# A change to a kernel

A Trainium2 kernel in Tile. Each change is traced through the code before it is run; then its result is given, and at the end why.

## The inputs

From the reference program:

~~~python
D_MODEL = 1024
BATCH = 1
SEQ = 2048
DEPTH = 2
DEC_BATCH = 8
DEC_SEQ = 1
PAST_LEN = 2048
PAGE_SIZE = 128
N_A_LAYERS = DEPTH // 2
N_B_LAYERS = DEPTH - N_A_LAYERS
E_A = D_MODEL
GROUP_CH = 16
N_GROUPS = E_A // GROUP_CH
P_STATE = 64
N_HEADS = 16
HEAD_DIM = D_MODEL // N_HEADS
E_B = N_HEADS * HEAD_DIM
Q_BLOCK = 128
SB_BIAS_INIT = -7.0
EPS = 1e-6
kernel_name = 'yoco_s5_stickbreak_decoder_step'
F32 = jnp.float32
~~~

The reference program's inputs, by name, type and shape:

~~~text
x_prompt: float32 [1, 2048, 1024]
x_sample: float32 [8, 1, 1024]
c_prompt: float32 [1, 1024]
c_sample: float32 [8, 1024]
state_ssm_re: float32 [1, 8, 64, 64]
state_ssm_im: float32 [1, 8, 64, 64]
cache_k: float32 [160, 128, 16, 64]
cache_v: float32 [160, 128, 16, 64]
page_table: int32 [8, 16]
g_pre_a: float32 [1, 1024]
g_post_a: float32 [1, 1024]
w_mod_a: float32 [1, 1024, 3072]
b_mod_a: float32 [1, 3072]
w_in_a: float32 [1, 1024, 2048]
lam_re: float32 [1, 64, 64]
lam_im: float32 [1, 64, 64]
log_dt: float32 [1, 64]
bmat_re: float32 [1, 64, 64, 16]
bmat_im: float32 [1, 64, 64, 16]
cmat_re: float32 [1, 64, 16, 64]
cmat_im: float32 [1, 64, 16, 64]
d_skip: float32 [1, 1024]
w_glu: float32 [1, 1024, 1024]
b_glu: float32 [1, 1024]
w_out_a: float32 [1, 1024, 1024]
g_kv: float32 [1024]
w_mod_kv: float32 [1024, 2048]
b_mod_kv: float32 [2048]
w_kv: float32 [1024, 2048]
g_pre_b: float32 [1, 1024]
g_post_b: float32 [1, 1024]
w_mod_b: float32 [1, 1024, 3072]
b_mod_b: float32 [1, 3072]
w_in_b: float32 [1, 1024, 2048]
sb_bias: float32 [1, 16]
w_out_b: float32 [1, 1024, 1024]
~~~

## The kernel

This version passes the check below. Parts that the changes do not touch are left out, as marked.

~~~python
from contextlib import ExitStack
import numpy as np
import concourse.bass as bass
import concourse.tile as tile
from concourse import mybir
FT = mybir.dt.float32
FR = mybir.dt.float32r
BF = mybir.dt.bfloat16
I32 = mybir.dt.int32
AF = mybir.ActivationFunctionType
OP = mybir.AluOpType
PSUM = bass.MemoryType.PSUM
DRAM = bass.MemoryType.DRAM
D = 1024
SEQ = 2048
NS = 8
NG = 64
GC = 16
PS = 64
NH = 16
HD = 64
PG = 128
NPG = 16
KT = 8
NGP = NG // 2
# ... lines 26 to 31 left out
class Kern:
    def __init__(self, tc, ins, outs, scr):
        self.tc, self.nc, self.I, self.O, self.scr = tc, tc.nc, ins, outs, scr
    def mm(self, out, lhsT, rhs, start, stop):
        self.nc.tensor.matmul(out, lhsT, rhs, start=start, stop=stop, skip_group_check=True)
    def tr(self, out, in_):
        n = in_.shape[0]
        b = in_.start_partition()
        self.nc.tensor.transpose(out, in_, self.idf[b:b + n, b:b + n])
    def rsqrt(self, pool, ss, n, m, tag):
# ... lines 42 to 47 left out
        for _ in range(3):
            nc.vector.scalar_tensor_tensor(t, y, -0.5, y, OP.mult, OP.mult)
            nc.vector.tensor_tensor(t, t, v, OP.mult)
            nc.vector.scalar_tensor_tensor(y, t, 1.5, y, OP.add, OP.mult)
        return y
    def pool(self, ctx, name, bufs=1, side="left"):
        return ctx.enter_context(self.tc.tile_pool(name=name, bufs=bufs, side=side, reuse_waits="tile"))
    def run(self, stop=99):
        with ExitStack() as ctx:
            self.ctx = ctx
            tc = self.tc
            self.cp = ctx.enter_context(tc.tile_pool(name="cp", bufs=1))
            with tc.tile_pool(name="ps", bufs=2, space=PSUM) as self.ps:
                self.nC = 2
                self.consts()
                self.rp = ctx.enter_context(tc.tile_pool(name="rp", bufs=3))
# ... lines 64 to 68 left out
                    self.phase_a2()
                    if stop <= 2:
                        return
                    self.phase_b1()
            if stop <= 3:
                return
# ... lines 75 to 80 stand in the diff
                if stop <= 4:
                    return
                self.phase_b3()
    def consts(self):
        nc, cp = self.nc, self.cp
# ... lines 86 to 89 left out
        sel = cp.tile([128, 32], FT, name="sel")
        sel2 = cp.tile([128, 32], FT, name="sel2")
        nc.vector.tensor_add(sel, self.idf[:, 0:32], self.idf[:, 32:64])
        nc.vector.tensor_add(sel2, self.idf[:, 64:96], self.idf[:, 96:128])
        nc.vector.tensor_add(sel, sel, sel2)
        self.sel = sel
        self.sel4 = cp.tile([128, 4], FT, name="sel4")
        nc.vector.tensor_reduce(self.sel4, self.idf.rearrange("p (a b) -> p a b", a=4), axis=mybir.AxisListType.X, op=OP.add)
# ... lines 98 to 103 left out
        self.zero = cp.tile([128, 1], FT, name="zero")
        nc.vector.memset(self.zero, 0.0)
        self.one = cp.tile([128, 1], FT, name="one")
        nc.vector.memset(self.one, 1.0)
    def psA(self):
        return self.ps.tile([128, 512], FT, tag="A", name="psA")
    def psB(self):
        return self.ps.tile([128, 2, 512], FT, tag="B", name="psB")
    def psC(self):
        return self.ps.tile([128, 512], FT, tag="C", name="psC", bufs=self.nC)
    def psZ(self):
        return self.ps.tile([128, 512], FT, tag="Z", name="psZ", bufs=3)
# ... lines 116 to 129 left out
    def silu_c(self, pool):
# ... lines 131 to 134 left out
        sg = pool.tile([72, 128], FT, name="csig")
        nc.scalar.activation(sg, c, AF.Tanh, scale=0.5)
# ... lines 137 to 143 left out
    def mod_wide(self, pool, w, c0, width, kparts):
# ... lines 145 to 148 left out
        for q in range(kparts):
            wt = pool.tile([128, step, width], FT, tag="mw", name="mw", bufs=4)
            nc.sync.dma_start(wt, dram(w, q * step * 128 * ncols + c0, [[ncols, 128], [128 * ncols, step], [1, width]]))
            for s in range(step):
                k = q * step + s
                g = k % 4
                self.mm(p[32 * g:32 * g + 32, :], self.cT[:, k, :], wt[:, s, :], k < 4, k >= 4)
        m = pool.tile([128, width], FT, tag="msb", name="msb")
        nc.scalar.activation(m, p, AF.Copy)
        nf = width // 128
        p = self.psC()
        for f in range(nf):
            self.mm(p[:, f * 9:(f + 1) * 9], m[:, f * 128:(f + 1) * 128], self.sel[:, 0:9], True, True)
        return p[:, :9 * nf].rearrange("p (f n) -> p f n", n=9)
    def mod_finish(self, p, dst, f0, nf, b_mod, g, one):
        nc = self.nc
        d = dst[:, f0:f0 + nf, :]
        sh = [128, nf, 9]
        nc.vector.tensor_add(d, p, self.vT[:, b_mod + f0:b_mod + f0 + nf, None].to_broadcast(sh))
        if g is not None:
            gg = self.vT[:, g + f0:g + f0 + nf, None].to_broadcast(sh)
            nc.vector.scalar_tensor_tensor(d, d, one, gg, OP.add, OP.mult)
    def mod_tiles(self, kind, n):
        return [self.cp.tile([128, KT, 9], FT, name=f"mod_{kind}{i}") for i in range(n)]
    def mods_later(self, pool, todo):
        nc = self.nc
        jobs = [(j, f) for j in todo for f in range(KT)]
        def load(j, f):
            w, c0 = j[0], j[1]
            ncols = w.shape[-1]
            ts = []
            for q in range(2):
                t = pool.tile([128, 4, 128], FT, tag="mw", name="mw", bufs=3)
# ... lines 182 to 188 stand in the diff
                nxt = load(*jobs[i + 1])
            p = self.psC()[:, :128]
# ... lines 191 to 210 stand in the diff
        n = [0]
        def t(shape=(128, NGP), dt=FT):
            n[0] += 1
            return pool.tile(list(shape), dt, name=f"s5t{n[0]}", tag=f"s5t{n[0]}")
        lam = t((96, 128))
# ... lines 216 to 219 left out
        V.tensor_copy(lam[64:96].rearrange("p (a b) -> p a b", a=2), ldt[:, :, None].to_broadcast([32, 2, 64]))
        p = self.psB()[:, 0]
        self.tr(p[:, :96], lam)
# ... lines 223 to 226 left out
        def rnd(x, scale):
            k = t()
            V.tensor_scalar(k, x, scale, MAGIC, OP.mult, OP.add)
            V.tensor_scalar(k, k, MAGIC, None, OP.subtract)
            return k
        def expf(x):
# ... lines 233 to 235 left out
            V.scalar_tensor_tensor(r, k, -0.693359375, xc, OP.mult, OP.add)
            V.scalar_tensor_tensor(r, k, 2.12194440e-4, r, OP.mult, OP.add)
# ... lines 238 to 264 left out
        f4, q4, f2, odd, sg, d1, d2 = t(), t(), t(), t(), t(), t(), t()
# ... lines 266 to 277 left out
        W = t((128, 2, NGP))
# ... lines 279 to 310 left out
        def raw(src):
            st = pool.tile([32, 2048], FT, tag="s5raw", name="s5raw", bufs=2)
            nc.scalar.dma_start(st, dram(src, 0, [[2048, 32], [1, 2048]]))
            return st
        for ri, nm in enumerate(("cmat_re", "cmat_im")):
            st = pool.tile([32, 16, 2, 64], FT, tag="s5raw", name="s5raw", bufs=2)
# ... lines 317 to 323 left out
        for ri, nm in enumerate(("bmat_re", "bmat_im")):
            st = raw(I[nm]).rearrange("q (m c) -> q c m", c=16)
# ... lines 326 to 384 left out
        self.h0S = self.s5c.tile([128, NS, NG], FT, name="h0S")
        p = self.psB()[:, 0]
        for a in range(4):
            st = pool.tile([128, 128], FT, tag="s5h", name="s5h", bufs=2)
# ... lines 389 to 396 left out
        for g2 in range(2):
# ... lines 398 to 404 left out
    def s5_prep(self, gp):
        nc, sp = self.nc, self.sp
        V, G = nc.vector, nc.gpsimd
# ... lines 408 to 412 left out
        B = P[:, 18:50].rearrange("p (r c) -> p r c", r=2)
# ... lines 414 to 418 left out
        V.tensor_mul(u1, B[:, :, None, :].to_broadcast(sh), apr[:, None, 0:8, None].to_broadcast(sh))
        V.tensor_mul(u2, B[:, ::-1][:, :, None, :].to_broadcast(sh), api[:, None, 0:8, None].to_broadcast(sh))
        G.tensor_sub(EP[:, 0], u1[:, 0], u2[:, 0])
        G.tensor_add(EP[:, 1], u1[:, 1], u2[:, 1])
# ... lines 423 to 425 left out
        V.tensor_mul(x1, w[:, :, None, :].to_broadcast(sh), vr[:, None, :, None].to_broadcast(sh))
        V.tensor_mul(x2, w[:, ::-1][:, :, None, :].to_broadcast(sh), vi[:, None, :, None].to_broadcast(sh))
        G.tensor_sub(tab[:, 0], x1[:, 0], x2[:, 0])
        G.tensor_add(tab[:, 1], x1[:, 1], x2[:, 1])
# ... lines 430 to 432 left out
        V.tensor_mul(t1, C[:, :, None, :].to_broadcast(sh), apr[:, None, :, None].to_broadcast(sh))
        V.tensor_mul(t2, C[:, ::-1][:, :, None, :].to_broadcast(sh), api[:, None, :, None].to_broadcast(sh))
        for g2 in range(2):
            s = slice(g2 * 64, g2 * 64 + 64)
            G.tensor_add(F9[0:64, g2], t1[s, 0], t2[s, 0])
            G.tensor_sub(F9[64:128, g2], t1[s, 1], t2[s, 1])
        return gp, P, EP, tab, F9
    def s5_first(self, gp, P, EP, tab, F9):
        nc, sp = self.nc, self.sp
# ... lines 442 to 448 stand in the diff
        nc.sync.dma_start(U[0:16, :, 264:272], us)
        wE = tile_([128, 2, 128], "wE", 2)
        p = self.psC()
        for ri in range(2):
            self.tr(p[:, ri * 128:(ri + 1) * 128], EP[:, ri].rearrange("p j c -> p (j c)"))
        nc.scalar.activation(wE, p[:, :256].rearrange("p (r m) -> p r m", r=2), AF.Copy)
        p = self.psC()
        for g2 in range(2):
            self.mm(p[g2 * 32:g2 * 32 + 32, :128], P[:, 148 + g2 * 16:180 + g2 * 16], F9[:, g2, 0:8, :], True, True)
        kt = tile_([64, 128], "kt")
        nc.scalar.activation(kt, p[:64, :128], AF.Copy)
        V.scalar_tensor_tensor(kt[:, 0:16], self.dmask, self.dcol[:, gp:gp + 1], p[:64, 0:16], OP.mult, OP.add)
        T = tile_([128, 2, 128], "T", 2)
        for g2 in range(2):
            g = 2 * gp + g2
            nc.sync.dma_start(dram(self.kpad, g * 3840 + 112, [[240, 16], [1, 128]]), kt[g2 * 32:g2 * 32 + 16])
        for g2 in range(2):
            g = 2 * gp + g2
            nc.sync.dma_start(T[:, g2], dram(self.kpad, g * 3840, [[16, 8], [240, 16], [1, 128]]))
        tabf = tab.rearrange("p r a b -> p r (a b)")
        e = self.psB()
        for ri in range(2):
            for g2 in range(2):
                self.mm(e[g2 * 64:g2 * 64 + 64, ri, :272], wE[:, ri, g2 * 64:g2 * 64 + 64], U[:, g2], True, True)
        nc.scalar.activation(self.esamp[:, :, gp, :], e[:, :, 264:272], AF.Copy)
        c_ = tabf[:, 0:1].to_broadcast([128, 2, 256])
        s_ = tabf[:, 1:2].to_broadcast([128, 2, 256])
# ... lines 476 to 478 left out
        G.tensor_add(d[:, 0], A[:, 0], Bt[:, 0])
        G.tensor_sub(d[:, 1], A[:, 1], Bt[:, 1])
        sg = tile_([128, 2, 256], "A", 2)
        r8 = P[:, 146:147].to_broadcast([128, 256])
        for ri in range(2):
            V.tensor_tensor_scan(sg[:, ri], r8, d[:, ri], 0.0, OP.mult, OP.add)
        A2, B2 = tile_([128, 2, 256], "B", 2), tile_([128, 2, 256], "d")
# ... lines 486 to 497 stand in the diff
        return gp, T, U, F9, S
    def s5_second(self, gp, T, U, F9, S):
        nc, sp = self.nc, self.sp
        yg = sp.tile([128, 2, 272], FT, tag="yg", name="yg", bufs=2)
        for g2 in range(2):
            g = 2 * gp + g2
            y = self.psC()[:, :272]
            self.mm(y, T[:, g2], U[:, g2], True, False)
            self.mm(y, F9[:, g2, 1:9, :], S[:, g2], False, True)
            nc.scalar.activation(yg[:, g2], y, AF.Gelu_apprx_tanh)
            nc.sync.dma_start(dram(self.ygT, g * 16 * NC1, [[256, 8], [NC1, 16], [1, 256]]), yg[:, g2, 0:256])
        nc.sync.dma_start(dram(self.ygT, gp * 32 * NC1 + SEQ, [[NC1, 16], [16 * NC1, 2], [1, 8]]),
                          yg[0:16, :, 256:264])
    def s5_states(self, pool):
        nc, O = self.nc, self.O
        p = self.psC()
        self.tr(p[:64, :128], self.fin.rearrange("p r q -> p (r q)"))
# ... lines 515 to 519 left out
        for ri, nm in enumerate(("state_ssm_re", "state_ssm_im")):
            st = pool.tile([128, 2, 128], FT, tag="sst", name="s5h")
            nc.sync.dma_start(st, dram(self.I[nm], 0, [[128, 128], [16384, 2], [1, 128]]))
            p = self.psC()
# ... lines 524 to 530 left out
        for ri, nm in enumerate(("s_ssm_re", "s_ssm_im")):
# ... lines 532 to 538 left out
            st = pool.tile([128, 2, 128], FT, tag="sst", name="sst")
            nc.scalar.activation(st, p[:, :256].rearrange("p (a b) -> p a b", a=2), AF.Copy)
            nc.sync.dma_start(dram(O[nm], 0, [[128, 128], [16384, 2], [1, 128]]), st)
    def split_w(self, pool, w, ncols, c0, width):
        nc = self.nc
        hi = pool.tile([128, KT, width], FR, tag="wh", name="wh", bufs=2)
        lo = pool.tile([128, KT, width], FR, tag="wl", name="wl", bufs=2)
        for q in range(2):
            raw = self.rp.tile([128, 4, width], FT, tag="wraw", name="wraw")
# ... lines 548 to 559 left out
    def x_block(self, xp, cb):
        nc, I = self.nc, self.I
        xt = []
# ... lines 563 to 574 left out
    def h_block(self, xp, cb, xt, sc, sh):
        nc = self.nc
        hi, lo = self.h[cb]
# ... lines 578 to 588 left out
    def phase_a1(self):
# ... lines 590 to 596 left out
        with ExitStack() as c1:
# ... lines 598 to 604 left out
            W = lambda slot: self.split_w(wp, I["w_in_a"], 2 * D, slot * 128, 128)
            with ExitStack() as c2:
                early = self.pool(c2, "early")
                xp = self.pool(c2, "xp", side="right")
                sc, sh = self.mod_tiles("a", 2)
                with ExitStack() as c3:
# ... lines 611 to 614 left out
                    for f in range(2):
                        self.mod_finish(self.mod_wide(mp, I["w_mod_a"], f * 512, 512, 4), sh, f * 4, 4, b, None, 0)
                        self.mod_finish(self.mod_wide(mp, I["w_mod_a"], D + f * 512, 512, 4), sc, f * 4, 4, b + 8, g, 1.0)
                        if f == 0:
                            xt = self.x_block(xp, 0)
                            w = [W(0), W(1)]
                self.h_block(xp, 0, xt, sc, sh)
                with ExitStack() as c3:
                    xq = self.pool(c3, "xq", side="right")
                    xt = self.x_block(xq, 1)
# ... lines 625 to 629 left out
            with ExitStack() as c2:
                xp = self.pool(c2, "xp2", side="right")
# ... lines 632 to 646 left out
        for c0, n in (((0, 512),) if cb < 3 else ((0, 256), (256, 264))):
# ... lines 648 to 663 left out
    def linears(self, wp, ep, w):
        I = self.I
        W = lambda slot: self.split_w(wp, I["w_in_a"], 2 * D, slot * 128, 128)
# ... lines 667 to 670 left out
        units = self.s5_units()
        gp = 0
# ... lines 673 to 680 left out
        for _ in units:
            pass
    def s5_units(self):
        a = self.s5_prep(0)
        prev = None
        for gp in range(NGP):
            nxt = self.s5_prep(gp + 1) if gp + 1 < NGP else None
# ... lines 688 to 693 left out
    def linears_tail(self, wp, ep):
        I = self.I
# ... lines 696 to 700 left out
    def sample_cols(self, pool, xs, sc, sh, hhi, hlo, cols, extra=None):
# ... lines 702 to 710 left out
        for s_, b_, hi, lo in ([(sc, sh, hhi, hlo)] + ([extra] if extra else [])):
# ... lines 712 to 716 left out
    def stage_w(self, slot, w, ncols, c0):
# ... lines 718 to 722 left out
        self.W[slot] = his, los
        def load():
            for k in range(KT):
                for a in range(2):
                    raw = self.rp.tile([128, 512], FT, tag="wraw", name="wraw")
                    nc.sync.dma_start(raw, dram(w, k * 128 * ncols + c0 + a * 512, [[ncols, 128], [1, 512]]))
                    s = slice(a * 512, a * 512 + 512)
                    nc.scalar.activation(his[k][:, s], raw, AF.Copy)
                    (nc.gpsimd if k % 2 else nc.vector).tensor_sub(los[k][:, s], raw, his[k][:, s].bitcast(FT))
                    yield
        return load()
    def load_w(self, *a):
        for _ in self.stage_w(*a):
            pass
    def fm_r(self, out, whi, wlo, c, hhi, hlo):
        n = 3 * KT
        i = 0
        for k in range(KT):
            for a, b in ((whi, hhi), (whi, hlo), (wlo, hhi)):
                self.mm(out, a[k][:, c], b[:, k], i == 0, i == n - 1)
                i += 1
    def tm_r(self, out, M, hhi, hlo, cols, whi, wlo):
        n = 3 * KT
        i = 0
        for k in range(KT):
            for a, b in ((hhi, whi), (hhi, wlo), (hlo, whi)):
                for h in range(2):
                    self.mm(out[h][:M], a[:, k, cols], b[k][:, h * 512:h * 512 + 512], i == 0, i == n - 1)
                i += 1
    def out_proj(self, xpool, M, yhi, ylo, cols, whi, wlo, x_src, G, dst):
        nc = self.nc
        if self.nC == 2:
# ... lines 755 to 761 stand in the diff
        ss = xpool.tile([128, 2], FT, tag="ss", name="ss")[:M]
        for h in range(2):
            jk = xpool.tile([128, 512], BF, tag="jk", name="jk")[:M]
            nc.scalar.activation(jk, p[h][:M], AF.Square, accum_out=ss[:, h:h + 1])
        nc.vector.tensor_add(ss[:, 0:1], ss[:, 0:1], ss[:, 1:2])
        rs = self.rsqrt(xpool, ss[:, 0:1], M, 1, "rs")
        for h in range(2):
            c = slice(h * 512, h * 512 + 512)
            xo = xpool.tile([128, 512], FT, tag="xo", name="xo")[:M]
            nc.vector.scalar_tensor_tensor(xo, p[h][:M], rs, G[:M, c], OP.mult, OP.mult)
            (nc.vector if h else nc.gpsimd).tensor_add(x[:, c], x[:, c], xo)
        nc.sync.dma_start(dst, x)
    def phase_a2(self):
        nc, tc, I = self.nc, self.tc, self.I
        self.W = {}
        with ExitStack() as c2:
            xp = self.pool(c2, "a2x", side="right")
            yp = self.pool(c2, "a2y", side="right")
            gp = self.pool(c2, "a2g", side="right")
            rp = self.pool(c2, "a2r", side="right")
# ... lines 782 to 785 left out
            mods = self.mods_later(rp, [
                (wa, 2 * D, ga, o["b_mod_a"] + 16, o["g_post_a"], 0.0, self.gD[0]),
                (wb, 0, self.mb[1], o["b_mod_b"], None, 0.0, None),
                (wb, D, self.mb[0], o["b_mod_b"] + 8, o["g_pre_b"], 1.0, None),
                (wk, 0, self.mkv[1], o["b_mod_kv"], None, 0.0, None),
                (wk, D, self.mkv[0], o["b_mod_kv"] + 8, o["g_kv"], 1.0, None),
                (wb, 2 * D, gb, o["b_mod_b"] + 16, o["g_post_b"], 0.0, self.gD[1])])
# ... lines 793 to 798 stand in the diff
            def gate_in(H, jj):
                n = 264 if (H, jj) == (0, 0) else 256
                hi = gp.tile([128, KT, 264], FR, tag="ghi", name="ghi")
                lo = gp.tile([128, KT, 264], FR, tag="glo", name="glo")
                ts = []
                for k in range(KT):
                    t = gp.tile([128, 264], FT, tag="yg", name="yg", bufs=8)
                    self.load_cols(t, self.ygT, k, H, jj)
                    nc.scalar.activation(hi[:, k, :n], t[:, :n], AF.Copy)
                    nc.vector.tensor_sub(lo[:, k, :n], t[:, :n], hi[:, k, :n].bitcast(FT))
                    ts.append(t)
                return hi, lo, ts
            todo = [(H, jj) for H in range(2) for jj in range(4)]
            g = gate_in(0, 0)
            self.load_w("w1", I["w_out_a"], D, 0)
            for c, (H, jj) in enumerate(todo):
                n = 264 if c == 0 else 256
                yhi = yp.tile([128, KT, 264], FR, tag="yhi", name="yhi")
                ylo = yp.tile([128, KT, 264], FR, tag="ylo", name="ylo")
                hi, lo, ts = g
                for f in range(KT):
                    z = yp.tile([128, 264], FT, tag="z", name="z", bufs=2)
                    self.load_cols(z, self.zT, f, H, jj)
                    p = self.psA()[:, :n]
                    self.fm_r(p, *self.W["w0"], slice(f * 128, f * 128 + 128), hi[:, :, :n], lo[:, :, :n])
                    sg = yp.tile([128, 264], FT, tag="sg", name="sg")[:, :n]
                    nc.scalar.activation(sg, p, AF.Sigmoid, bias=self.vT[:, bg + f:bg + f + 1])
# ... lines 826 to 835 left out
                for q in range(2):
                    off = (H * 1024 + 2 * jj + q) * D
                    rows = [[8 * D, 128], [1, D]]
                    self.out_proj(xp, 128, yhi, ylo, slice(q * 128, q * 128 + 128), *self.W["w1"],
                                  dram(I["x_prompt"], off, rows), Ga, dram(self.x1, off, rows))
                if c == 0:
                    gs = xp.tile([128, D], FT, tag="x", name="gsr", bufs=2)[:8]
                    nc.sync.dma_start(gs, self.gD[0, 1:9])
                    self.out_proj(xp, 8, yhi, ylo, slice(256, 264), *self.W["w1"],
                                  I["x_sample"].rearrange("a b d -> (a b) d"), gs, self.x1[SEQ:NC1])
            assert next(mods, None) is None
# ... lines 847 to 852 left out
    def norm_rows(self, xp, t):
        nc = self.nc
        xt = []
        ss = xp.tile([128, 2], FT, tag="ss", name="ss")
        for i in range(2):
            x = xp.tile([128, D], FT, tag="x", name="x", bufs=2)
            nc.sync.dma_start(x, self.x1[t * 256 + i * 128:t * 256 + i * 128 + 128])
            nc.scalar.activation(self.psB(), x.rearrange("p (h n) -> p h n", h=2), AF.Square, accum_out=ss[:, i:i + 1])
            xt.append(x)
        rs = self.rsqrt(xp, ss, 128, 2, "rs")
        for i in range(2):
            nc.vector.tensor_scalar(xt[i], xt[i], rs[:, i:i + 1], None, OP.mult)
        return xt
# ... lines 866 to 872 stand in the diff
                for i in range(2):
                    self.tr(p[:, i * 128:i * 128 + 128], xt[i][:, k * 128:(k + 1) * 128])
                h = xp.tile([128, 256], FT, tag="h", name="h", bufs=2)
                nc.scalar.activation(h, p[:, :256], AF.Identity, scale=sc[:, k, 0:1], bias=sh[:, k, 0:1])
# ... lines 877 to 887 stand in the diff
        self.kT = self.scr("kT", [2, D, SEQ])
        self.qT = self.scr("qT", [2, D, SEQ])
# ... lines 890 to 928 stand in the diff
                for i in range(2):
                    self.tr(p[:, i * 128:i * 128 + 128], kf[:, i * 128:i * 128 + 128])
                pk = op.tile([128, 2, 128], FT, tag="pk", name="pk")
                nc.scalar.activation(pk, p[:, :256].rearrange("p (i f) -> p i f", i=2), AF.Copy)
                nc.sync.dma_start(dram(O["p_k"], t * 256 * D + f * 128, [[D, 128], [128 * D, 2], [1, 128]]), pk)
            late = []
            def k_block(f, t, n, h):
                p = fm_block(f, n, h, self.W["w0"])
                kf = op.tile([128, 264], FT, tag="kf", name="kf")
                nc.scalar.activation(kf[:, :n], p, AF.Copy)
                o = op.tile([128, 2, 256], FR, tag="kq", name="kq")
# ... lines 940 to 946 stand in the diff
                late.append((f, t, kf))
            def v_block(i, t, h):
                M = 128 if i < 2 else 8
                p = self.psB()
                self.tm_r([p[:, 0], p[:, 1]], M, *h, slice(i * 128, i * 128 + M), *self.W["w1"])
                for a in range(2):
# ... lines 953 to 955 left out
                    else:
                        nc.scalar.activation(v, p[:M, a], AF.Copy)
                    dst = dram(O["p_v"], (t * 256 + i * 128) * D + a * 512, [[D, 128], [1, 512]]) if i < 2 else \
                        dram(O["s_v"], a * 512, [[D, 8], [1, 512]])
                    nc.sync.dma_start(dst, v)
            def sample_rows(dst):
                for half in range(2):
                    ps = self.psC()
                    for fi in range(4):
                        self.tr(ps[:8, fi * 128:fi * 128 + 128], scol[:, half * 4 + fi])
# ... lines 966 to 1011 stand in the diff
            for _ in units:
                pass
    def sample_setup(self):
        nc, I, cp = self.nc, self.I, self.cp
        self.pt = cp.tile([1, NS * NPG], I32, name="pt")
        nc.sync.dma_start(self.pt, dram(I["page_table"], 0, [[NS * NPG, 1], [1, NS * NPG]]))
        self.page_dmas = []
        self.npages = I["cache_k"].shape[0]
        self.sbias = cp.tile([128, NH], FT, name="sbias")
        nc.sync.dma_start(self.sbias, dram(I["sb_bias"], 0, [[0, 128], [1, NH]]))
        self.scolb = cp.tile([128, 1], FT, name="scolb")
        nc.sync.dma_start(self.scolb, dram(I["sb_bias"], 0, [[0, 8], [1, 16], [1, 1]]))
        self.wsD = self.scr("wsD", [NS, 128, NPG * NH])
    def page(self, dst, cache, s, pg, c0, width):
        nc = self.nc
        ld, (r,) = nc.values_load_multi_w_load_instructions(
            self.pt[:, s * NPG + pg:s * NPG + pg + 1], engines=[mybir.EngineType.SP], min_val=0, max_val=self.npages - 1)
        if len(self.page_dmas) >= 8:
            info = mybir.DependencyInfo(mybir.DependencyClass.NoSync, mybir.DependencyReason.SCHED_ONLY)
            for i in ld:
                self.tc.add_manual_dep(i.ins, self.page_dmas[-8], info, reason="registers")
        d = nc.sync.dma_start(dst, cache[bass.ds(r, 1)].rearrange("a p h d -> (a p) (h d)")[:, c0:c0 + width])
# ... lines 1034 to 1039 stand in the diff
                qb = sp.tile([128, 512], FT, tag="qb", name="qb")
                nc.sync.dma_start(qb, dram(self.qs, s * D + a * 512, [[0, 128], [1, 512]]))
                for pg in range(NPG):
                    kp = sp.tile([128, 512], FT, tag="kp", name="kp", bufs=2)
                    self.page(kp, I["cache_k"], s, pg, a * 512, 512)
# ... lines 1045 to 1084 stand in the diff
            W = sp.tile([128, 4, NPG * NH + 16], FT, tag="W", name="W")
            nc.gpsimd.memset(W[:, :, NPG * NH:], 0.0)
            nc.sync.dma_start(W[:, :, :NPG * NH], dram(self.wsD, r * 4 * 128 * 256, [[256, 128], [128 * 256, 4], [1, 256]]))
            for half in range(2):
                zb = sp.tile([128, 4, 4], FT, tag="zbs", name="zbs")
                nc.sync.dma_start(zb, dram(self.zbT, half * 512 * NC1 + SEQ + r * 4, [[NC1, 128], [128 * NC1, 4], [1, 4]]))
                p = self.psA()
                for pg in range(NPG):
                    for s in range(4):
                        vp = sp.tile([128, 512], FT, tag="vp", name="vp", bufs=4)
                        self.page(vp, I["cache_v"], r * 4 + s, pg, half * 512, 512)
                        self.mm(p[s * 32:s * 32 + 32], W[:, s, pg * 16:pg * 16 + 32], vp, pg == 0, pg == NPG - 1)
                        if s % 2:
                            yield
                m = self.rp.tile([128, 8, HD], FT, tag="wraw", name="m")
                nc.vector.tensor_mul(m, p.rearrange("p (h d) -> p h d", h=8),
                                     self.sel[:, half * 8:half * 8 + 8, None].to_broadcast([128, 8, HD]))
                mf = m.rearrange("p h d -> p (h d)")
                p = self.psC()
                for k in range(4):
                    self.mm(p[:, k * 4:k * 4 + 4], mf[:, k * 128:k * 128 + 128], self.sel4, True, True)
                ys = sp.tile([128, 2, 16], FR, tag="ys", name="ys")
# ... lines 1107 to 1113 left out
    def phase_b2(self, lp):
        nc, tc, I, O = self.nc, self.tc, self.I, self.O
        self.yT = self.scr("yT", [2, D, NC1])
        with ExitStack() as c:
            sp = self.pool(c, "b2s", side="right")
# ... lines 1119 to 1127 left out
                t = lp.tile([128, 8, 128], FT, tag="V", name="V", bufs=3)
# ... lines 1129 to 1138 left out
            def front(u):
                hp, m, half, h, par, n = u
# ... lines 1141 to 1144 left out
                bias = self.sbias[:, h:h + 1]
                if par is None:
                    for a in range(2):
                        q = slice(a * 128, a * 128 + 128)
                        L = n if a else n - 128
                        z = self.psZ()
                        zz = z[:, :n]
                        self.mm(zz, qq[:, q], x[:, :n], True, False)
                        self.mm(zz, ql[:, q], x[:64, :n], False, False)
                        self.mm(zz[:, L - 128:n], self.idb, self.msk[:, :n - L + 128], False, True)
                        nc.scalar.activation(s[:, a * 512:a * 512 + n], zz, AF.Sigmoid, scale=0.125, bias=bias)
# ... lines 1156 to 1159 left out
                    (nc.gpsimd if TP else nc.vector).tensor_scalar(v3(cc, 0), s3, -1.0, 1.0, OP.mult, OP.add)
                    rev = cc[:, 0:N][:, ::-1]
                    nc.vector.tensor_tensor_scan(rev, rev, self.bnd[m % 4][:, ::-1], 1.0, OP.mult, OP.add)
                    nc.vector.tensor_mul(s3, s3, v3(cc, 1))
                    for a in range(2):
                        carry[h, a] = cc[:, a * (n + 1):a * (n + 1) + 1]
# ... lines 1166 to 1173 stand in the diff
                    self.mm(z, ql[:, q], x[:64, b:b + w], False, not last)
                    if last:
                        self.mm(z[:, w - 128:w], self.idb, self.msk[:, :128], False, True)
                    nc.scalar.activation(s[:, b:b + w], z, AF.Sigmoid, scale=0.125, bias=bias)
                ENG_T(nc, self, cc, s, z, n, h)
# ... lines 1179 to 1186 left out
                nc.vector.tensor_tensor_scan(rev, rev, self.zero.to_broadcast([128, n]), init, OP.mult, OP.add)
# ... lines 1188 to 1190 left out
            def back(u, s):
                hp, m, half, h, par, n = u
                if not par:
                    wT[h] = ap.tile([128, 8, 256], FT, tag="wT", name="wT", bufs=4)
                for a in ((0, 1) if par is None else (par,)):
                    nn = n - 128 if par is None and a == 0 else n
                    so = 512 * a if par is None else 0
                    for b in range(0, nn // 128, 4):
                        nb = min(4, nn // 128 - b)
                        p = self.psC()
# ... lines 1201 to 1209 left out
            def vals(u, wt):
                hp, m, half, h, par, n = u
# ... lines 1212 to 1217 left out
                for kt in range(nk):
                    c0 = 128 if kt == nk - 1 and (half or m < 4) else 0
# ... lines 1220 to 1222 left out
                if half == 0:
# ... lines 1224 to 1229 left out
                    nc.sync.dma_start(dram(self.yT, hp * 128 * NC1 + m * 256, [[NC1, 128], [D * NC1, 2], [1, 256]]), y.bitcast(FT))
# ... lines 1231 to 1236 left out
            carry, wT, o_, late = {}, {}, [None], []
            us = []
            for hp in range(NH // 2):
                for m in range(8):
                    for half in ((1, 0) if m >= 4 else (0,)):
                        for h in (2 * hp, 2 * hp + 1):
                            for par in ((None,) if half == m // 4 and m % 4 < 2 else range(2)):
                                us.append((hp, m, half, h, par, min((2 * m + (par is None or par) + 1) * 128 - half * 1024, 1024)))
# ... lines 1245 to 1248 left out
            for i, u in enumerate(us):
                hp, m, half, h, par, n = u
                if i % NU == 0:
                    load_x(hp, 1)
                if i % NU == 28 and hp < 7:
                    load_x(hp + 1, 0)
                if not par and h % 2 == 0 and half == (1 if m >= 4 else 0) and (hp, m) != (7, 7):
                    load_q(*((hp, m + 1) if m < 7 else (hp + 1, 0)))
# ... lines 1257 to 1263 stand in the diff
            for x in pend:
                back(*x)
            late.pop()()
            for g in (samples, wload):
                for _ in g:
                    pass
    def phase_b3(self):
        nc, tc, I, O = self.nc, self.tc, self.I, self.O
        with ExitStack() as c:
            xp = self.pool(c, "b3x", side="right")
            yp = self.pool(c, "b3y", 2, side="right")
            Gb = xp.tile([128, D], FT, name="Gb")
            nc.sync.dma_start(Gb, dram(self.gD, 9 * D, [[0, 128], [1, D]]))
            ow = self.W["w0"]
            for t in range(8):
                n = 264 if t == 7 else 256
                y = [yp.tile([128, KT, 264], FR, tag=g, name=g) for g in ("yhi", "ylo")]
                for a in range(2):
                    nc.sync.dma_start(y[a].bitcast(FT)[:, :, :n], dram(self.yT, a * D * NC1 + t * 256, [[NC1, 128], [128 * NC1, KT], [1, n]]))
                for i in range(2):
                    off = (t * 256 + i * 128) * D
                    rows = [[D, 128], [1, D]]
                    self.out_proj(xp, 128, y[0], y[1], slice(i * 128, i * 128 + 128), ow[0], ow[1],
                                  dram(self.x1, off, rows), Gb, dram(O["y_prompt"], off, rows))
                if t == 7:
                    gs = xp.tile([128, D], FT, tag="x", name="gsr", bufs=2)
# ... lines 1290 to 1324 left out
~~~

## The check

Each version is built for the chip and then run in the instruction-level simulator with its race detector on. The run must end, and the outputs must be finite and agree with the reference within bounds. A version can fail by a data race, a semaphore race, a deadlock, NaN or inf, wrong values, a read of memory that it has not written, or a refusal by the build. The simulator fills memory that was never written with NaN and refuses most reads of bytes that still belong to an earlier tile. Tile gives a tile its slot at its first write; tiles of one tag take their slots in the order in which the code first writes them, while other ready work may be reordered; a deadlock over slots is found when the kernel is built.

## Change 1, to the kernel above

~~~diff
--- before.py
+++ after.py
@@ -75,6 +75,7 @@
             with ExitStack() as c:
                 self.ps = c.enter_context(tc.tile_pool(name="ps2", bufs=2, space=PSUM, reuse_waits="tile"))
                 self.nC = 3
+                self.turn = 0
                 lp = self.pool(c, "b2l")
                 self.wr = self.pool(c, "wr2")
                 self.phase_b2(lp)
@@ -182,7 +183,20 @@
                 nc.sync.dma_start(t, dram(w, q * 512 * ncols + c0 + f * 128, [[ncols, 128], [128 * ncols, 4], [1, 128]]))
                 ts.append(t)
             return ts
+        def finish(m, j, f):
+            p = self.psC()[:, :9]
+            self.mm(p, m, self.sel[:, 0:9], True, True)
+            w, c0, dst, b, g, one, gd = j
+            self.mod_finish(p[:, None, :], dst, f, 1, b, g, one)
+            if gd is not None and f % 4 == 3:
+                p = self.psC()
+                for q in range(4):
+                    self.tr(p[:9, q * 128:q * 128 + 128], dst[:, f - 3 + q])
+                r = self.rp.tile([128, 512], FT, tag="wraw", name="mrow")[:9]
+                nc.vector.tensor_copy(r, p[:9])
+                nc.sync.dma_start(gd[:, (f - 3) * 128:(f + 1) * 128], r)
         nxt = load(*jobs[0])
+        late = None
         for i, (j, f) in enumerate(jobs):
             cur = nxt
             if i + 1 < len(jobs):
@@ -191,20 +205,14 @@
             for k in range(KT):
                 g = k % 4
                 self.mm(p[32 * g:32 * g + 32, :], self.cT[:, k, :], cur[k // 4][:, g, :], k < 4, k >= 4)
-            m = pool.tile([128, 128], FT, tag="msb", name="msb")
+            m = pool.tile([128, 128], FT, tag="msb", name="msb", bufs=2)
             nc.scalar.activation(m, p, AF.Copy)
-            p = self.psC()[:, :9]
-            self.mm(p, m, self.sel[:, 0:9], True, True)
-            w, c0, dst, b, g, one, gd = j
-            self.mod_finish(p[:, None, :], dst, f, 1, b, g, one)
-            if gd is not None and f % 4 == 3:
-                p = self.psC()
-                for q in range(4):
-                    self.tr(p[:9, q * 128:q * 128 + 128], dst[:, f - 3 + q])
-                r = pool.tile([128, 512], FT, tag="mrow", name="mrow")[:9]
-                nc.vector.tensor_copy(r, p[:9])
-                nc.sync.dma_start(gd[:, (f - 3) * 128:(f + 1) * 128], r)
+            if late:
+                finish(*late)
+            late = (m, j, f)
             yield
+        finish(*late)
+        yield
     def s5_params(self, pool):
         nc, I, cp = self.nc, self.I, self.cp
         V = nc.vector
@@ -442,7 +450,7 @@
         V, G = nc.vector, nc.gpsimd
         tile_ = lambda shape, tag, bufs=1, dt=FT: sp.tile(shape, dt, tag=tag, name=tag, bufs=bufs)
         U = tile_([128, 2, 272], "U", 2)
-        G.memset(U[:, :, 256:272], 0.0)
+        V.memset(U[:, :, 256:272], 0.0)
         nc.sync.dma_start(U[:, :, 0:256], dram(self.uV, gp * 2 * 32768, [[256, 128], [32768, 2], [1, 256]]))
         us = dram(self.uS, gp * 2 * 128, [[8, 16], [128, 2], [1, 8]])
         nc.sync.dma_start(U[112:128, :, 256:264], us)
@@ -486,12 +494,12 @@
         V.tensor_mul(A2, sg, c_)
         V.tensor_mul(B2, sg[:, ::-1], s_)
         S = tile_([128, 2, 272], "S", 2)
-        G.memset(S[:, :, 0:1], 0.0)
-        G.memset(S[:, :, 264:272], 0.0)
+        V.memset(S[:, :, 0:1], 0.0)
+        V.memset(S[:, :, 264:272], 0.0)
+        nc.scalar.activation(S[:, :, 256:264], self.h0S[:, :, 2 * gp:2 * gp + 2].rearrange("p s g -> p g s"), AF.Copy)
         for g2 in range(2):
             s = slice(g2 * 64, g2 * 64 + 64)
-            G.tensor_copy(S[:, g2, 256:264], self.h0S[:, :, 2 * gp + g2])
-            G.tensor_sub(S[0:64, g2, 1:256], A2[s, 0, 0:255], B2[s, 0, 0:255])
+            (V if g2 else G).tensor_sub(S[0:64, g2, 1:256], A2[s, 0, 0:255], B2[s, 0, 0:255])
             G.tensor_add(S[64:128, g2, 1:256], A2[s, 1, 0:255], B2[s, 1, 0:255])
         V.tensor_sub(self.fin[:, 0, gp:gp + 1], A2[:, 0, 255:256], B2[:, 0, 255:256])
         V.tensor_add(self.fin[:, 1, gp:gp + 1], A2[:, 1, 255:256], B2[:, 1, 255:256])
@@ -755,7 +763,8 @@
             p = self.psB()
             p = [p[:, 0], p[:, 1]]
         else:
-            p = [self.psZ(), self.psZ()]
+            self.turn ^= 1
+            p = [self.psA(), self.psA()] if self.turn else [self.psZ(), self.psZ()]
         x = xpool.tile([128, D], FT, tag="x", name="xres", bufs=2)[:M]
         nc.sync.dma_start(x, x_src)
         self.tm_r(p, M, yhi, ylo, cols, whi, wlo)
@@ -793,6 +802,7 @@
             for i, _ in enumerate(self.stage_w("w0", I["w_glu"], D, 0)):
                 if i % 2:
                     next(mods)
+            next(mods)
             Ga = xp.tile([128, D], FT, name="Ga")
             nc.sync.dma_start(Ga, dram(self.gD, 0, [[0, 128], [1, D]]))
             bg = self.vo["b_glu"]
@@ -866,7 +876,7 @@
     def norm_cols(self, xp, hp, t, xt, mods):
         nc = self.nc
         sc, sh = mods
-        hi, lo = (hp.tile([128, KT, 264], FR, tag=f"{g}{t % 2}", name=f"{g}{t % 2}") for g in ("hi", "lo"))
+        hi, lo = (hp[t % 2].tile([128, KT, 264], FR, tag=f"{g}{t % 2}", name=f"{g}{t % 2}") for g in ("hi", "lo"))
         def go():
             for k in range(KT):
                 p = self.psC()
@@ -877,11 +887,11 @@
                 nc.scalar.activation(hi[:, k, :256], h, AF.Copy)
                 (nc.gpsimd if k % 2 else nc.vector).tensor_sub(lo[:, k, :256], h, hi[:, k, :256].bitcast(FT))
                 yield
-            if t == 0:
+            if t == 1:
                 xs = xp.tile([128, D], FT, tag="x", name="xs", bufs=2)[:8]
                 nc.sync.dma_start(xs, self.x1[SEQ:NC1])
                 self.sample_cols(xp, xs, sc, sh, hi, lo, slice(256, 264))
-        n = 264 if t == 0 else 256
+        n = 264 if t == 1 else 256
         return go(), hi[:, :, :n], lo[:, :, :n]
     def phase_b1(self):
         nc, tc, I, O = self.nc, self.tc, self.I, self.O
@@ -890,39 +900,34 @@
         self.qs = self.scr("qs", [NS, D])
         self.zbT = self.scr("zbT", [D, NC1])
         with ExitStack() as c:
+            hp1 = self.pool(c, "b1h1", side="right")
             op = self.pool(c, "b1o", 2, side="right")
             sp = self.pool(c, "b1s", side="right")
-            hp = self.pool(c, "b1h", side="right")
             xp = self.pool(c, "b1x", side="right")
+            hp = (self.pool(c, "b1h0", side="right"), hp1)
             self.sample_setup()
             units = self.sample_keys(sp)
-            acc = [0.0]
-            def more(w):
-                acc[0] += w
-                while acc[0] >= 1:
-                    acc[0] -= 1
-                    next(units, None)
-            def fm_block(f, n, h, w):
-                p = self.psA()[:, :n]
+            def fm_block(f, n, h, w, deep=False):
+                p = (self.psB()[:, 0] if deep and f % 2 else self.psA())[:, :n]
                 self.fm_r(p, *w, slice(f * 128, f * 128 + 128), *h)
                 return p
             def parts_out(o, dst, f, t):
                 nc.sync.dma_start(dram(dst, f * 128 * SEQ + t * 256, [[SEQ, 128], [D * SEQ, 2], [1, 256]]), o.bitcast(FT))
             def q_block(f, t, n, h):
-                p = fm_block(f, n, h, self.W["w0"])
+                p = fm_block(f, n, h, self.W["w0"], True)
                 o = op.tile([128, 2, 256], FR, tag="kq", name="kq")
                 nc.scalar.activation(o[:, 0], p[:, :256], AF.Copy)
                 nc.vector.tensor_sub(o[:, 1], p[:, :256], o[:, 0].bitcast(FT))
                 parts_out(o, self.qT, f, t)
-                if t == 0:
+                if t == 1:
                     nc.vector.tensor_copy(scol[:, f], p[:, 256:264])
             def z_block(f, t, n, h):
-                p = fm_block(f, n, h, self.W["w1"])
+                p = fm_block(f, n, h, self.W["w1"], True)
                 z = op.tile([128, 264], FT, tag="kf", name="z")[:, :n]
                 nc.scalar.activation(z, p, AF.Sigmoid)
                 nc.vector.tensor_mul(z, z, p)
                 nc.sync.dma_start(self.zbT[f * 128:f * 128 + 128, t * 256:t * 256 + 256], z[:, :256])
-                if t == 0:
+                if t == 1:
                     nc.sync.dma_start(self.zbT[f * 128:f * 128 + 128, SEQ:NC1], z[:, 256:264])
             def k_rows(f, t, kf):
                 p = self.psC()
@@ -940,7 +945,7 @@
                 nc.vector.tensor_copy(o[:, 0], kf[:, :256])
                 nc.vector.tensor_sub(o[:, 1], kf[:, :256], o[:, 0].bitcast(FT))
                 parts_out(o, self.kT, f, t)
-                if t == 0:
+                if t == 1:
                     nc.vector.tensor_copy(scol[:, f], kf[:, 256:264])
                 if late:
                     k_rows(*late.pop())
@@ -966,46 +971,56 @@
                     qo = op.tile([128, 512], FT, tag="v", name="qo")
                     nc.scalar.activation(qo[:8], ps[:8], AF.Copy)
                     nc.sync.dma_start(dram(dst, half * 512, [[D, 8], [1, 512]]), qo[:8])
-            scol = hp.tile([128, KT, 8], FT, name="scol")
+            scol = hp1.tile([128, KT, 8], FT, name="scol")
             steps = [(ps, t) for ps in range(2) for t in range(8)]
             mods = (self.mb, self.mkv)
             cols, *h = self.norm_cols(xp, hp, 0, self.norm_rows(xp, 0), mods[0])
             for _ in cols:
                 pass
             self.load_w("w1", I["w_in_b"], 2 * D, D)
+            total = 8 * 2 * NPG + 6
+            done = [0, 0]
+            def more():
+                done[0] += 1
+                while done[1] < total * done[0] // (13 * 16):
+                    done[1] += 1
+                    next(units, None)
             for s, (ps, t) in enumerate(steps):
-                n = 264 if t == 0 else 256
-                share = 0.0 if s == 0 else 136 / (15 * 16 - 12)
+                n = 264 if t == 1 else 256
                 nxt = steps[s + 1] if s + 1 < 16 else None
+                cols = iter(())
                 for f in range(KT):
+                    next(cols, None)
                     (k_block if ps else q_block)(f, t, n, h)
-                    more(share)
+                    if s > 1:
+                        more()
+                    if f == 0 and nxt:
+                        xt = self.norm_rows(xp, nxt[1])
                     if f == 3 and nxt:
-                        xt = self.norm_rows(xp, nxt[1])
+                        cols, *nh = self.norm_cols(xp, hp, nxt[1], xt, mods[nxt[0]])
                 if late:
                     k_rows(*late.pop())
-                if t == 0:
+                if t == 1:
                     sample_rows(O["s_k"] if ps else self.qs)
-                if nxt:
-                    cols, *nh = self.norm_cols(xp, hp, nxt[1], xt, mods[nxt[0]])
                 if (ps, t) == (0, 7):
                     self.load_w("w0", I["w_kv"], 2 * D, 0)
                 if ps == 0:
                     for f in range(KT):
-                        if nxt:
+                        next(cols, None)
+                        z_block(f, t, n, h)
+                        if s > 1:
+                            more()
+                else:
+                    for i in range(3 if t == 1 else 2):
+                        for _ in range(4):
+                            if s > 1:
+                                more()
+                        for _ in range(2):
                             next(cols, None)
-                        z_block(f, t, n, h)
-                        more(share)
-                else:
-                    for i in range(3 if t == 0 else 2):
-                        for _ in range(4):
-                            more(share)
-                            if nxt:
-                                next(cols, None)
                         v_block(i, t, h)
+                for _ in cols:
+                    pass
                 if nxt:
-                    for _ in cols:
-                        pass
                     h = nh
                 if (ps, t) == (0, 7):
                     self.load_w("w1", I["w_kv"], 2 * D, D)
@@ -1034,6 +1049,7 @@
         self.page_dmas.append(d.ins.name)
     def sample_keys(self, sp):
         nc, I = self.nc, self.I
+        chain = iter(())
         for s in range(NS):
             zs = sp.tile([128, NPG, NH], FT, tag="zs", name="zs", bufs=2)
             for a in range(2):
@@ -1045,40 +1061,50 @@
                     nc.vector.tensor_mul(kp, kp, qb)
                     nc.vector.tensor_reduce(zs[:, pg, a * 8:a * 8 + 8], kp.rearrange("p (h d) -> p h d", h=8),
                                             axis=mybir.AxisListType.X, op=OP.add)
-                    if pg % 2 and (a, pg) != (1, NPG - 1):
-                        yield
-            p = self.psC()
-            for a in range(2):
-                self.tr(p[:, a * 128:a * 128 + 128], zs[:, a * 8:a * 8 + 8].rearrange("p g h -> p (g h)"))
-            sg = sp.tile([128, 2, 128], FT, tag="sg", name="sg")
-            nc.scalar.activation(sg, p[:, :256].rearrange("p (a t) -> p a t", a=2), AF.Sigmoid, scale=0.125, bias=self.scolb)
-            c = sp.tile([128, 2, 129], FT, tag="c", name="c")
-            nc.vector.tensor_scalar(c[:, :, 0:128], sg, -1.0, 1.0, OP.mult, OP.add)
-            nc.vector.memset(c[:, :, 128:129], 1.0)
-            for a in range(2):
-                nc.vector.tensor_tensor_scan(c[:, a, 0:128][:, ::-1], c[:, a, 0:128][:, ::-1],
-                                             self.zero.to_broadcast([128, 128]), 1.0, OP.mult, OP.add)
-            p = self.psC()
-            for a in range(2):
-                self.tr(p[:1, a * 128:a * 128 + 128], c[:, a, 0:1])
-            E = sp.tile([1, 24, NH], FT, tag="E", name="E")
-            nc.vector.memset(E, 1.0)
-            nc.vector.tensor_copy(E[:, 0:15].rearrange("p g h -> p (g h)"), p[:1, 16:256])
-            for st in (1, 2, 4, 8):
-                nc.vector.tensor_mul(E[:, 0:16], E[:, 0:16], E[:, st:16 + st])
-            p = self.psC()
-            for a in range(2):
-                self.mm(p[:, a:a + 1], E[:, a * 8:a * 8 + 8].rearrange("p g h -> p (g h)"), self.one[:1], True, True)
-            Ec = sp.tile([128, 2], FT, tag="Ec", name="Ec")
-            nc.vector.tensor_copy(Ec, p[:, :2])
-            p = self.psC()
-            for a in range(2):
-                nc.vector.scalar_tensor_tensor(sg[:, a], c[:, a, 1:129], Ec[:, a:a + 1], sg[:, a], OP.mult, OP.mult)
-                self.tr(p[:, a * 128:a * 128 + 128], sg[:, a])
-            ws = sp.tile([128, NPG, NH], FT, tag="zs", name="ws", bufs=2)
-            nc.scalar.activation(ws.rearrange("p g h -> p (g h)"), p[:, :256], AF.Copy)
-            nc.sync.dma_start(self.wsD[s], ws.rearrange("p g h -> p (g h)"))
+                    if pg % 3 == 2:
+                        next(chain, None)
+                    yield
+            chain = self.sample_weights(sp, s, zs)
+        for _ in chain:
             yield
+    def sample_weights(self, sp, s, zs):
+        nc = self.nc
+        p = self.psC()
+        for a in range(2):
+            self.tr(p[:, a * 128:a * 128 + 128], zs[:, a * 8:a * 8 + 8].rearrange("p g h -> p (g h)"))
+        sg = sp.tile([128, 2, 128], FT, tag="sg", name="sg")
+        nc.scalar.activation(sg, p[:, :256].rearrange("p (a t) -> p a t", a=2), AF.Sigmoid, scale=0.125, bias=self.scolb)
+        c = sp.tile([128, 2, 129], FT, tag="c", name="c")
+        nc.vector.tensor_scalar(c[:, :, 0:128], sg, -1.0, 1.0, OP.mult, OP.add)
+        nc.vector.memset(c[:, :, 128:129], 1.0)
+        for a in range(2):
+            nc.vector.tensor_tensor_scan(c[:, a, 0:128][:, ::-1], c[:, a, 0:128][:, ::-1],
+                                         self.zero.to_broadcast([128, 128]), 1.0, OP.mult, OP.add)
+        yield
+        p = self.psC()
+        for a in range(2):
+            self.tr(p[:1, a * 128:a * 128 + 128], c[:, a, 0:1])
+        E = sp.tile([1, 24, NH], FT, tag="E", name="E")
+        nc.vector.memset(E, 1.0)
+        nc.vector.tensor_copy(E[:, 0:15].rearrange("p g h -> p (g h)"), p[:1, 16:256])
+        for st in (1, 2, 4, 8):
+            nc.vector.tensor_mul(E[:, 0:16], E[:, 0:16], E[:, st:16 + st])
+        yield
+        p = self.psC()
+        for a in range(2):
+            self.mm(p[:, a:a + 1], E[:, a * 8:a * 8 + 8].rearrange("p g h -> p (g h)"), self.one[:1], True, True)
+        Ec = sp.tile([128, 2], FT, tag="Ec", name="Ec")
+        nc.vector.tensor_copy(Ec, p[:, :2])
+        for a in range(2):
+            nc.vector.scalar_tensor_tensor(sg[:, a], c[:, a, 1:129], Ec[:, a:a + 1], sg[:, a], OP.mult, OP.mult)
+        yield
+        p = self.psC()
+        for a in range(2):
+            self.tr(p[:, a * 128:a * 128 + 128], sg[:, a])
+        ws = sp.tile([128, NPG, NH], FT, tag="zs", name="ws", bufs=2)
+        nc.scalar.activation(ws.rearrange("p g h -> p (g h)"), p[:, :256], AF.Copy)
+        nc.sync.dma_start(self.wsD[s], ws.rearrange("p g h -> p (g h)"))
+        yield
     def sample_vals(self, sp):
         nc, I = self.nc, self.I
         for r in range(2):
@@ -1166,8 +1192,7 @@
                     return s
                 diag = half * 1024 + n == (2 * m + par + 1) * 128
                 q = slice(par * 128, par * 128 + 128)
-                for b in range(0, n, 512):
-                    w = min(512, n - b)
+                for b, w in {640: ((0, 384), (384, 256))}.get(n, [(b, min(512, n - b)) for b in range(0, n, 512)]):
                     last = diag and b + w == n
                     z = self.psZ()[:, :w]
                     self.mm(z, qq[:, q], x[:, b:b + w], True, False)
@@ -1257,7 +1282,7 @@
                 pend.append((u, front(u)))
                 if len(pend) > LAG:
                     back(*pend.pop(0))
-                if i % 11 in (0, 3, 6, 9):
+                if (i + 1) * 13 // 30 > i * 13 // 30:
                     next(samples, None)
                 if i % 16 == 5:
                     next(wload, None)
~~~

### Trace

1. Hunks in order.
- `run`: adds `self.turn = 0`.
- `mods_later`: the tail becomes `finish`, run one job late; `msb` gets bufs 2; the `mrow` tile moves to `self.rp`, tag `wraw`; one extra yield.
- `s5_first`: memsets of `U` and `S` move to VectorE; the `h0S` copy becomes one ScalarE activation; one `tensor_sub` moves to VectorE.
- `out_proj`: alternates PSUM tags A and Z when `nC` is 3.
- `phase_a2`: one extra `next(mods)`.
- `norm_cols`: two pools `hp[0]`, `hp[1]`; sample columns move to t == 1.
- `phase_b1`: pool order; `deep` uses `psB`; `t == 0` becomes `t == 1`; new `more`; `norm_rows` at f == 0, `norm_cols` at f == 3.
- `sample_keys`: the tail becomes generator `sample_weights`, tag `zs` bufs 2.
- `front`: n = 640 split 384 + 256.
- b2 loop: new pacing of `samples`.

2. `mods` counts. There are 6 × 8 = 48 jobs and now 49 yields. `stage_w` yields 16 times, giving 8 nexts, jobs 0..7. The added ninth next runs job 8 and `finish` of job 7, whose f % 4 == 3 writes columns 512:1024 of `gD[0]` before `Ga` reads it. The remaining nexts sit in left-out lines 826 to 835. The passing code needed 40 more for its closing assert; now 49 − 9 = 40. The counts agree.

3. `msb` slots. Job i writes m(i), then `finish` reads m(i−1). m(i+1) takes the slot of m(i−1), whose reader is already issued. Two slots suffice. `mrow` under `wraw` is [128, 512] fp32, the same size as `raw`, written and read by its DMA inside `finish`. Job 15 finishes `mb[0]` and job 47 finishes `gD[1]` before phase_a2 ends.

4. `s5_first`. The memsets are single-operand SBUF writes, legal on VectorE. The activation reads `h0S[:, :, 2gp:2gp+2]` as [128, 2, 8] into `S[:, :, 256:264]`, also [128, 2, 8], both from partition 0. For g2 = 1 the VectorE `tensor_sub` reads `A2[64:128]` and `B2[64:128]`, both starting in quadrant 2, so the two-input hang of the Trainium skill, "VectorE: DVE Perf Modes", which needs inputs in different quadrants, does not arise. The output starts at partition 0 with 64 partitions. Whether the builder accepts that shift on VectorE rests on no printed line.

5. PSUM in `ps2`. Tags: A 2 banks (already used by `psA` in `sample_vals`), C 3, Z 3, total 8. `out_proj` takes both A slots on odd calls; both are read by the Square and the `scalar_tensor_tensor` within the same call. No new tag, 8 of 8 banks. In b1 the pool holds A 2, B 4, C 2; `deep` uses existing tag B, and each such tile is evacuated in its own block.

6. b1 order of `hi`/`lo`. Step s = 0 reads hi0. At f == 3 `norm_cols` makes hi1; `next(cols)` at f = 4..7 writes k = 0..3, z blocks f = 0..3 write k = 4..7, and z block f = 4 runs the t == 1 sample tail. Step 1 reads hi1 with n = 264 and writes a new hi0, whose earlier tile was last read in step 0. Step 7 (t = 7, hi1) writes hi0 with `mods[1]`. For ps = 1, four nexts in the k loop plus four in the v loop cover k = 0..7, and `for _ in cols` drains the tail. Tag `x` bufs 2: `xs` is written after all transposes of `xt`, so a slot is free.

7. `qs` and `more`. `sample_rows(self.qs)` runs in step 1; `more` starts at s = 2, so `qb` reads `qs` after it is written. Calls: 6 × 16 for ps = 0, and 8 × 16 + 4 for ps = 1, total 228, above 208. `units` yields 8 × 32 + 4 = 260; total = 262. The generator is exhausted, and further nexts return None.

8. Tag `zs`, two slots, first trips. Passing order of first writes: zs0, ws0, zs1, ws1; each tile's readers precede the tile two places later. New order: zs0 is written during s = 0. Then zs1 is first written at s = 1, a = 0, pg = 0. The chain of sample 0 advances at pg = 2, 5, 8, 11.
- pg 2: the transposes read zs0, its last readers.
- pg 11: ws0 is written; it needs a slot, and zs0's is free. Its DMA to `wsD[0]` follows.
- zs1 stays live to the chain of sample 1.

9. Next trip: s = 2, pg = 0 writes zs2. Live are zs1 (read at pg 2 of this trip) and ws0 (released when its DMA ends). zs2 takes ws0's slot, which depends on nothing later. pg 2 reads zs1; pg 11 writes ws1 into zs1's slot. Middle trips repeat: zs(s) follows ws(s−2), ws(s−1) follows zs(s−1). Last: after s = 7, `for _ in chain` reads zs7, and ws7 takes the slot of ws6. No tile waits on a reader issued after it, so no slot cycle forms.

10. Other chain tags, bufs 1. `sg`, `c`, `E`, `Ec` of sample s are all last read by the fourth piece, at pg 11 of a = 0, before the next chain begins. Ten nexts per sample cover four pieces. Each `psC` tile is written and read inside one piece: the `Ec` matmul tile is copied before the yield, and the last piece takes a new tile. `more` is called between blocks, so no other C tile is held open.

11. `late` and tag `kf` (bufs 2). `k_rows` of block f−1 runs inside block f as before; `z` under the same tag is used only for ps = 0. At t == 1, `scol` is filled for all f before `sample_rows`, and `v_block(2)` reads columns 256:264 of hi1, written by the tail in the previous step.

12. Space. hi and lo keep shape [128, 8, 264] for both parities; `msb` adds 512 bytes per partition and `mrow` frees 2048 in `a2r`. The pool reorder changes only which earlier tiles each pool reuses, with `reuse_waits="tile"`. The total cannot be formed from the printed lines.

13. `front`, n = 640: blocks (0, 384), (384, 256); last has b + w = 640, mask on z[:, 128:256], global columns 512:640, the same columns as before. Both widths fit a bank. The b2 pacing only shifts `samples`, which is drained after the loop. `wsD` is fully written before b2.

14. Weighing. No certain fault appears. The riskiest new access is the shared tag `zs` with two samples overlapping; it closes because `next(chain, None)` at pg 2 reads zs(s−1) before ws(s−1) is written at pg 11. Next come the `Ga` read, closed by the added `next(mods)`, and the left-out counts of `next(mods)`. Residual risks are a slot deadlock from the earlier `norm_cols` or a build refusal for space. The version is forecast to pass.

Verdict before the run: it passes the check (chance of passing: 70 in 100).

### Result

The version passed the check.

## Why change 1 passed

A near version produced NaN or inf:

~~~text
NonfiniteError: gD_90 has 65536 nan elements, 50%
~~~

From that version to this one:

~~~diff
--- before.py
+++ after.py
@@ -803,4 +803,5 @@
                 if i % 2:
                     next(mods)
+            next(mods)
             Ga = xp.tile([128, D], FT, name="Ga")
             nc.sync.dma_start(Ga, dram(self.gD, 0, [[0, 128], [1, D]]))
~~~

The weakest place was the read of `self.gD` into `Ga`. The change delays `finish` by one job: the k-th `next(mods)` runs job k−1 and the `finish` of job k−2. `stage_w` yields 16 times, so `if i % 2` gives 8 calls: jobs 0 to 7, `finish` only for jobs 0 to 6. Job 3 stores columns 0:512 of `self.gD[0]`. Columns 512:1024 are stored by `nc.sync.dma_start(gd[:, (f - 3) * 128:(f + 1) * 128], r)` at f = 7, which now needs a ninth call. Before the change that store stood inside job 7, so eight calls covered it.

The added `next(mods)` above `Ga = xp.tile([128, D], FT, name="Ga")` is that ninth call. The rule comes from the code: both stores must be traced before the load, since a store traced later does not feed it.

The near version lacks only that line. Its message names `gD_90` with 65536 NaN elements, 50%. The count is that of the `Ga` load, the first printed load from `self.gD`: its pattern `[[0, 128], [1, D]]` covers 128 × 1024 = 131072 elements, and the unwritten half is 128 × 512 = 65536, NaN by the simulator's fill. On a chip the load could take stale DRAM bytes (not run).

The trace in hindsight. Step 2 decided it: the ninth call stores columns 512:1024 before `Ga` loads.

False in step 2: "needed 40 more for its closing assert". A bare `yield` returns None, so `assert next(mods, None) is None` holds at any count; the 40 rested on left-out lines.

False in step 3: "Job 15 finishes `mb[0]`". Jobs 8 to 15 fill `self.mb[1]`; `self.mb[0]` ends with job 23.

False in step 10: `sg`, `c`, `E` and `Ec` are not all last read by the fourth piece. `c`, `E` and `Ec` are last read in the third piece, at pg 8; only `sg` is read in the fourth. All are still read before the next chain begins.

Step 9's slot for ws7 was a guess. Step 3's finish of job 47 and step 12's space rested on left-out lines. The pass settles, for the build and simulator, the partition shift of step 4, the space, and the `zs` slots.

To carry over. When a generator's tail work is delayed by one step, recount the `next` calls traced before each reader of what the tail writes. An assert on `next(g, None) is None` checks nothing if the generator uses a bare `yield`.
